# A change to a kernel

A Trainium2 kernel in raw Bass. Each change is traced through the code before it is run; then its result is given, and at the end why.

## The inputs

From the reference program:

~~~python
D_MODEL = 1024
BATCH = 1
SEQ = 128
DEPTH = 2
DEC_BATCH = 1
DEC_SEQ = 512
PAST_LEN = 128
GRID_W = 64
HEAD_DIM = 64
N_Q_HEADS = 8
N_KV_HEADS = 2
Q_PER_KV = N_Q_HEADS // N_KV_HEADS
ATTN_W = N_Q_HEADS * HEAD_DIM
KV_W = N_KV_HEADS * HEAD_DIM
WINDOW = 128
BLOCK = 128
ATTN_SCALE = 0.125
ROPE_THETA = 10000.0
NEG = -1e30
RWKV_HEADS = 4
RWKV_W = RWKV_HEADS * HEAD_DIM
DECAY_RANK = 64
ICLR_RANK = 64
GATE_RANK = 128
SHIFT_WIDTH = 3
DECAY_SCALE = 0.6065306597126334
GN_EPS = 64e-5
RWKV_IN_W = 3 * RWKV_W + GATE_RANK + 2 * DECAY_RANK + 2 * ICLR_RANK
RWKV_SPLITS = (RWKV_W, 2 * RWKV_W, 3 * RWKV_W, 3 * RWKV_W + GATE_RANK,
               3 * RWKV_W + GATE_RANK + 2 * DECAY_RANK)
FNET_GROUPS = 4
FNET_W = FNET_GROUPS * HEAD_DIM
MIX_W = ATTN_W + RWKV_W + FNET_W
IN_W = ATTN_W + 2 * KV_W + RWKV_IN_W + FNET_W
IN_SPLITS = (ATTN_W, ATTN_W + KV_W, ATTN_W + 2 * KV_W, ATTN_W + 2 * KV_W + RWKV_IN_W)
D_FF = -(-8 * D_MODEL // (3 * 256)) * 256
RMS_EPS = 1e-6
~~~

The reference program's inputs, by name, type and shape:

~~~text
x_prompt: float32 [1, 128, 1024]
x_sample: float32 [1, 512, 1024]
cache_k: float32 [1, 2, 128, 2, 64]
cache_v: float32 [1, 2, 128, 2, 64]
state_rwkv: float32 [1, 2, 2, 4, 64, 64]
c: float32 [1, 1024]
c_ctx: float32 [1024]
w_ada: float32 [2, 1024, 6144]
b_ada: float32 [2, 6144]
norm_mix_g: float32 [2, 1024]
norm_ffn_g: float32 [2, 1024]
w_in: float32 [2, 1024, 2176]
w_out: float32 [2, 1024, 1024]
attn_sink: float32 [2, 8]
rwkv_shift_w: float32 [2, 3, 1152]
rwkv_w0: float32 [2, 2, 256]
rwkv_w_up: float32 [2, 2, 64, 256]
rwkv_a0: float32 [2, 2, 256]
rwkv_a_up: float32 [2, 2, 64, 256]
rwkv_g_up: float32 [2, 128, 256]
rwkv_k_k: float32 [2, 256]
rwkv_k_a: float32 [2, 256]
rwkv_r_k: float32 [2, 4, 64]
rwkv_ln_g: float32 [2, 256]
rwkv_ln_b: float32 [2, 256]
ffn_w_in: float32 [2, 1024, 5632]
ffn_w_out: float32 [2, 2816, 1024]
norm_final_g: float32 [1024]
~~~

## The kernel

This version passes the check below. Parts that the changes do not touch are left out, as marked.

~~~python
import math
import numpy as np
import concourse.bass as bass
from concourse import mybir
from contextlib import ExitStack
D = 1024
NC_ = 128
NL = 512
T = NL + NC_
DEPTH = 2
KT = D // 128
DFF = 2816
# ... lines 13 to 27 left out
PARTS = ((0, 6), (6, 12), (12, 17), (17, 22))
# ... lines 29 to 32 left out
QW = T // 4
# ... lines 34 to 36 left out
def chunk_order():
    proj = [("rw", i) for i in range(5)] + [("q", 0), ("q", 1), ("k", 0), ("v", 0), ("fn", 0), ("fn", 1)]
    order = [(0, "ada", i) for i in range(4)]
    for l in range(DEPTH):
        ahead = [(l + 1, "ada", i) for i in range(8)] if l + 1 < DEPTH else []
# ... lines 42 to 52 left out
        order += wo[:2] + ahead[:2] + wo[2:3] + ahead[2:4] + wo[3:] + ahead[4:6]
# ... lines 54 to 56 left out
        order += ffn[:1] + ahead[6:] + ffn[1:]
# ... lines 58 to 82 left out
UNITS = split_units()
NUNIT = len(UNITS)
UNIT_OF = {x[0]: n for n, x in enumerate(UNITS)}
NPROJ = UNIT_OF[("out", 0)]
FFN0 = UNIT_OF[("gate", 0)]
# ... lines 88 to 180 left out
    def __init__(self, sem, per_layer, primed=0):
        self.sem, self.per, self.made, self.primed = sem, per_layer, 0, primed
# ... lines 183 to 185 left out
    def upto(self, l, n):
        assert l * self.per + n + self.primed > 0
        return l * self.per + n + self.primed
# ... lines 189 to 194 left out
        self.eng, self.sem, self.n = eng, sem, 0
# ... lines 196 to 201 left out
def build(nc, I, O):
# ... lines 203 to 209 left out
    with ctx:
# ... lines 211 to 235 left out
        mats = sb("mats", [128, 9, 128])
# ... lines 237 to 272 left out
        with ExitStack() as part:
            def sbp(name, shape):
                return part.enter_context(nc.sbuf_tensor(name, shape, f32r))
# ... lines 276 to 283 left out
        h_lo = sbr("h_lo", [128, KT, T])
# ... lines 285 to 296 left out
        ident, swapm, onesD, ones64, mean64 = (mats[:, i, :] for i in range(5))
# ... lines 298 to 312 left out
        rot = mixv(15366, T)
# ... lines 314 to 366 left out
        rate_sq = (e01[:, 0, :], rot)
# ... lines 368 to 376 left out
        ps = [PS[:, i, :] for i in range(8)]
# ... lines 378 to 395 left out
        wh_ready = sig("wh_ready", NUNIT)
        wl_ready = sig("wl_ready", NUNIT, primed=4)
# ... lines 398 to 406 left out
        sq_used = sig("sq_used", 2 * (KT - 1))
        sq_pair = sig("sq_pair", 6)
# ... lines 409 to 494 left out
        def unit_weights(l, u):
# ... lines 496 to 500 left out
            elif u == NPROJ:
                parts = [rows_[:, 0:2, :].rearrange("p a t -> p (a t)")[:, 0:nk * 128].rearrange("p (k c) -> p k c", k=nk)
                         for rows_ in (row_lo[:, 13:15, :], in_lo[:, 4:6, :])]
            else:
                if u < NPROJ:
                    flat = (win0, win1)[u % 2].rearrange("p i c -> p (i c)")
                elif u == FFN0 + 2:
                    flat = wsplit
                elif u < FFN0 + 2 * NPLAIN:
                    flat = UNIT_AT[u % 2]
                else:
                    flat = F2_AT[(u - FFN0 - 2 * NPLAIN) % KT % 3]
# ... lines 513 to 532 left out
        def fast_in(q):
            first, second, left, right = slice(0, 4), slice(4, 8), slice(0, TH), slice(TH, T)
# ... lines 535 to 538 left out
        KK_SUM = [ps[4][:, 128 + QW * t:128 + QW * t + QW] for t in range(2)]
# ... lines 540 to 563 left out
        def _(e):
            e.dma_start(crow[0:8, :], I["c"][0].rearrange("(a p) -> a p", p=128)).then_inc(ld_const, 16)
            e.dma_start(crow[8:16, :], I["c_ctx"].rearrange("(a p) -> a p", p=128)).then_inc(ld_const, 16)
            e.dma_start(mats[:, :, :], I["t_mats"]).then_inc(ld_const, 16)
# ... lines 568 to 592 left out
            for n, (l, kind, i) in enumerate(CHUNKS):
# ... lines 594 to 602 left out
                if n >= SLOTS:
# ... lines 604 to 606 left out
                    elif old[0] == "f1" and old[1] >= NPLAIN:
# ... lines 608 to 618 left out
                elif kind == "rw":
                    w_ = 256 if i < 4 else 128
                    e.dma_start(dst[:, :, 0:w_], src(I["w_in"], 768 + 256 * i, w_)).then_inc(done, 16)
                elif kind == "q":
# ... lines 623 to 626 left out
                elif kind in ("k", "v", "fn"):
                    c0 = {"k": 512, "v": 640, "fn": 1920 + 128 * i}[kind]
                    e.dma_start(dst[:, :, 0:128], src(I["w_in"], c0, 128)).then_inc(done, 16)
                elif kind == "wo":
# ... lines 631 to 634 left out
                                    wo[l, 256 * g:256 * g + 256, c0:c0 + 256].rearrange(
                                        "(k p) c -> p k c", p=64)).then_inc(done, 16)
                    e.dma_start(dst[:, 4:8, :], wo[l, 512:1024, c0:c0 + 256].rearrange(
                        "(k p) c -> p k c", p=128)).then_inc(done, 16)
                elif kind == "f1":
                    for g in range(2):
                        e.dma_start(dst[:, :, 128 * g:128 * g + 128],
                                    src(I["ffn_w_in"], DFF * g + 128 * i, 128)).then_inc(done, 16)
                else:
                    a, b = PARTS[i // 4]
                    c0 = 256 * (i % 4)
                    e.dma_start(ring[:, sl, 0:(b - a) * 256].rearrange("p (k c) -> p k c", k=b - a),
                                I["ffn_w_out"][l, 128 * a:128 * b, c0:c0 + 256].rearrange(
                                    "(k p) c -> p k c", p=128)).then_inc(done, 16)
            e.wait_ge(sp_done.sem, sp_done.upto(DEPTH - 1, 7 * NFAST))
            e.dma_start(grow, I["norm_final_g"].partition_broadcast(128)).then_inc(ld_grow, 16)
            for t in range(5):
                e.wait_ge(y_act if t % 2 else y_dve, t // 2 + 1)
                dst = O["y_s"][0, 128 * t:128 * t + 128, :] if t < 4 else O["y_p"][0]
                e.dma_start(dst, xo[:, t, :]).then_inc(y_stored, 16)
            e.wait_ge(y_stored, 80)
        @block.gpsimd
        def _(e):
            own = Own(e, pool_own)
            nc.gpsimd.memset(eps[:, 0:1], RMS_EPS).then_inc(mn_zero, 1)
            nc.gpsimd.memset(eps[:, 1:2], 1e-12).then_inc(mn_zero, 1)
            nc.gpsimd.memset(eps[:, 2:3], GN_EPS).then_inc(mn_zero, 1)
            nc.gpsimd.memset(ones[:, :], 1.0).then_inc(mn_zero, 1)
            nc.gpsimd.memset(csil[:, :, :], 0.0).then_inc(mn_zero, 1)
            params(e, 0)
            e.wait_ge(mn_zero, 5)
            e.wait_ge(xT_ps, 11)
            for l in range(DEPTH):
                def weight_low(u):
# ... lines 669 to 676 stand in the diff
                    e.dma_start(attmask[:, :], I["t_attmask"]).then_inc(ld_tab, 16)
                    e.dma_start(reset[:, :], I["t_reset"]).then_inc(ld_tab, 16)
                layer_before(e, l)
                nc.gpsimd.memset(raw[:, :, 0:1], 0.0)
                nc.gpsimd.memset(raw[:, :, 513:514], 0.0)
                nc.gpsimd.memset(raw[:, :, 642:643], 0.0).then_inc(pads_zero(), 1)
                def rate_raw(t):
                    e.wait_ge(conv_out.sem, conv_out.upto(l, 4))
                    nc.gpsimd.tensor_scalar(rate[t], ush[:, 2 + t, :], par[:, PR_KK + t:PR_KK + t + 1], None,
                                            MUL).then_inc(kk_raw(), 1)
                def bonus_raw(t):
                    nc.gpsimd.tensor_tensor(bon[t], ush[:, t, :], ush[:, 2 + t, :], MUL).then_inc(rk_raw(), 1)
                def bonus_weighted(t):
                    e.wait_ge(rk_raw.sem, rk_raw.upto(l, t + 1))
                    nc.gpsimd.tensor_scalar(bon[t], bon[t], par[:, PR_RK + t:PR_RK + t + 1], None,
# ... lines 692 to 698 stand in the diff
                        kind(t)
                e.wait_ge(ld_rope.sem, ld_rope.upto(l, 16))
                for r in range(5):
                    weight_low(UNIT_OF[("q", 2)] + r)
                    dst = qt[:, r, 0:NL] if r < 4 else kt[:, 0:NL]
                    e.wait_ge(rot_raw.sem, rot_raw.upto(l, r + 1))
                    nc.gpsimd.tensor_tensor(dst, raw[:, r % 2, 0:NL], rope[:, 0, :], MUL).then_inc(rot_cos(), 1)
                weight_low(NPROJ - 1)
                for t in range(2):
                    bonus_weighted(t)
                taken(e, l, ("kvT", 0))
                e.dma_start(O["new_k"][0, l].rearrange("s h d -> s (h d)"), kvout[:, :]).then_inc(kv_stored(16), 16)
                e.dma_start(O["new_v"][0, l].rearrange("s h d -> s (h d)"), vtok[:, 512:640]).then_inc(kv_stored(16), 16)
                def state_in(t):
                    e.wait_ge(s0_ps.sem, s0_ps.upto(l, 2 * t))
                    for d in range(2):
                        for g in range(2):
                            e.dma_start(s0in[0:64, d, 64 * g:64 * g + 64],
                                        I["state_rwkv"][0, l, d, 2 * t + g]).then_inc(ld_state[t](16), 16)
                def unit_diagonals(g):
                    for n, (p, ht, d, t) in enumerate(GROUPS[g]):
                        e.wait_ge(lp_sb.sem, lp_sb.upto(l, 4 * g + n + 1))
                        nc.gpsimd.tensor_tensor(E1D[p], LP[p][:, :, BA, :],
                                                eye64[:, :].unsqueeze(1).to_broadcast([128, 2, 64]), ADD).then_inc(
                                                    diag_sb(), 1)
                    for n, (p, ht, d, t) in enumerate(GROUPS[g]):
                        e.wait_ge(left_sb.sem, left_sb.upto(l, 24 * g + n + 1))
                        nc.gpsimd.tensor_tensor(D2[p][:, 1, :, :], D2[p][:, 0, :, :],
                                                eye64[:, :].unsqueeze(1).to_broadcast([128, 2, 64]), ADD).then_inc(
                                                    unit_sb(), 1)
                state_in(0)
                unit_diagonals(0)
                state_in(1)
                for g in range(1, 4):
# ... lines 733 to 740 left out
                def add_squares(la, which, k):
                    e.wait_ge(sq_ready.sem, sq_ready.upto(la, which * KT + k + 1))
                    nc.gpsimd.tensor_tensor(sq[:, 1, :], sq[:, 1, :], sq[:, 0, :], ADD).then_inc(sq_pair(), 1)
                for u in range(NPROJ, FFN0):
                    weight_low(u)
                    k = u - NPROJ - 2
# ... lines 747 to 750 left out
                for u in range(FFN0, NUNIT):
                    weight_low(u)
# ... lines 753 to 756 left out
        def _(e):
# ... lines 758 to 772 left out
            def quarters(out, w, k, n, v):
                for c in range(4):
                    last = mm(out[32 * c:32 * c + 32, 0:QW], w, v[:, QW * c:QW * c + QW], start=(k == 0), stop=(k == n - 1))
                return last
            def spread(lat, cx, v):
                for at, n, c in ((0, QW, 0), (QW, QW, 1), (2 * QW, QW, 2), (3 * QW, NL - 3 * QW, 3), (NL, NC_, 3)):
                    w = mats[:, 5 + c, :]
                    out = cx[:, at - NL:at - NL + n] if at >= NL else lat[:, at:at + n]
                    last = mm(out, w, v[:, at - QW * c:at - QW * c + n], start=True, stop=True)
                return last
            for l in range(DEPTH):
# ... lines 784 to 787 left out
                def chunk(name, of=None):
                    key = (l if of is None else of,) + name
# ... lines 790 to 794 left out
                def norm_part(la, which, k):
# ... lines 796 to 799 left out
                    done = sq_used if k < KT - 1 else nsum_ready
                    quarters(ps[5], onesD[:, 0:32], k, KT, sq[:, k % 2, :]).then_inc(
                        done(), 1)
                def pair_part(which, k):
                    if k < KT - 2 and k not in PAIR_ENDS:
                        return
                    la = l if which else l + 1
                    if k in PAIR_ENDS:
                        e.wait_ge(sq_pair.sem, sq_pair.upto(l, (0 if which else 3) + k // 2 + 1))
                        quarters(ps[5], onesD[:, 0:32], k - 1, KT, sq[:, 1, :]).then_inc(sq_used(2), 2)
                    else:
                        norm_part(la, which, k)
                def last_part(k):
                    if k in PAIR_ENDS:
                        e.wait_ge(sq_pair.sem, sq_pair.upto(l, 3 + k // 2 + 1))
                    else:
                        e.wait_ge(sq_ready.sem, sq_ready.upto(DEPTH, k + 1))
                    if k in PAIR_ENDS or k >= KT - 2:
                        for at, c0, step in ((0, 0, 128), (128, NL, 0)):
                            for c in range(4):
                                last = mm(ps[5][32 * c:32 * c + 32, at:at + 128], onesD[:, 0:32],
                                          sq[:, k % 2, c0 + step * c:c0 + step * c + 128],
                                          start=(k == 1 and at == 0), stop=(k == KT - 1), skip_group_check=True)
                        last.then_inc((sq_used if k < KT - 1 else nsum_ready).sem, 2 if k in PAIR_ENDS else 1)
                    if k >= 1:
                        e.wait_ge(xo_sb, k)
                    for t in range(5):
                        out = ps[4 + 2 * (k % 2)][:, 128 * t:128 * t + 128] if t < 4 else ps[7][:, 0:128]
                        last = tr(out, x[:, k, 128 * t:128 * t + 128], ident)
                    last.then_inc(xo_ps, 1)
                def warm(n, bank=6):
                    for _ in range(n):
                        mm(ps[bank][:, 0:256], ident, mats[:, 0:2, :], start=True, stop=True)
                def inverse(which):
                    lat, cx = begin(("inv", which))
                    e.wait_ge(rms_inv.sem, rms_inv.upto(l, which + 1))
# ... lines 836 to 843 stand in the diff
                    if j >= 2:
                        e.wait_ge(mrow_sb.sem, mrow_sb.upto(la, j - 1))
                    bank = ps[6 + j % 2]
                    w = [chunk(("ada", 2 * j + i), la)[:, 0:2048].rearrange("p (k c) -> p k c", k=KT) for i in range(2)]
                    for k in range(KT):
                        for c in range(4):
                            last = mm(bank[32 * c:32 * c + 32, 0:128], csil[:, k, :],
                                      w[c // 2][:, k, 128 * (c % 2):128 * (c % 2) + 128],
                                      start=(k == 0), stop=(k == KT - 1))
                    last.then_inc(ada_done(2), 2)
                def ada_cols(j, la):
                    e.wait_ge(mrow_sb.sem, mrow_sb.upto(la, j + 1))
                    bank, at = (ps[4], 8 * ADA_BLOCK[j]) if j < 4 else (ps[5], 8 * j) if j < 11 else (ps[7], 256)
                    last = mm(bank[:, at:at + 8], mrow[:, :],
                              ident.rearrange("p (g s) -> p g s", g=4)[:, :, 0:2], start=True, stop=True)
                    last.then_inc(mcol_ps(), 1)
                def unit(u, order, total, first=0):
                    name, ck, g, nk = UNITS[u]
                    if first == 0:
                        begin(name)
                        e.wait_ge(wl_ready.sem, wl_ready.upto(l, u + 1))
                    i, lat, cx = acc_item(name)
                    which = 0 if u < NPROJ else 1
                    hi, lo = ((in_hi, in_lo) if which == 0 else (h_hi, h_lo)) if name[0] != "f2" else (hid_hi, hid_lo)
                    if name[0] == "out":
                        hi, lo = row_hi, row_lo
                    w_hi, w_lo = unit_weights(l, u)[2:]
                    for n, (k, p) in enumerate(order, first):
                        if u in (0, FFN0) and p == 0:
                            e.wait_ge(h_ready.sem, h_ready.upto(l, which * KT + k + 1))
                        if u in (0, FFN0) and p == 2:
                            e.wait_ge(hl_ready.sem, hl_ready.upto(l, which * KT + k + 1))
                        if name[:2] == ("f2", 0) and p == 0:
                            e.wait_ge(hid_split.sem, hid_split.upto(l, PARTS[name[2]][0] + k + 1))
                        if u == NPROJ and p == 0:
                            e.wait_ge(row_high.sem, row_high.upto(l, ROW_AT[k] + 1))
                        if u == NPROJ and p == 2:
                            e.wait_ge(row_low.sem, row_low.upto(l, ROW_AT[k] + 1))
                        w = (w_lo if p == 1 else w_hi)[:, k, :]
                        v = (lo[:, ROW_LO[k], :] if lo is row_lo else lo[:, k, :]) if p == 2 else (
                            hi[k] if hi is row_hi else hi[:, k, :])
# ... lines 885 to 925 left out
                if l == 0:
# ... lines 927 to 931 left out
                    ada_rows(0, l)
# ... lines 933 to 935 left out
                    ada_rows(1, l)
                    inverse(0)
                    ada_cols(1, l)
                    warm(8)
# ... lines 940 to 946 left out
                if l > 0:
                    warm(4)
                if l > 0:
                    inverse(0)
                warm(4, 3 if l > 0 else 6)
                if l > 0:
                    first_two(0)
                else:
                    for k0 in (0, KT // 2):
# ... lines 956 to 959 left out
                        if k0 == 0:
                            ada_rows(2, l)
                            ada_rows(3, l)
# ... lines 963 to 968 left out
                ada_rows(4, l)
                for m in range(2, 9):
                    whole(UNIT_OF[("rw", m)])
                    if m % 2 == 0:
                        ada_cols(3 + m // 2, l)
                    if m % 2 == 1:
                        ada_rows(4 + m // 2, l)
# ... lines 976 to 981 left out
                whole(UNIT_OF[("q", 0)])
                whole(UNIT_OF[("q", 1)])
# ... lines 984 to 986 left out
                whole(UNIT_OF[("q", 2)])
                swap(1)
                whole(UNIT_OF[("q", 3)])
                swap(2)
                whole(UNIT_OF[("k", 0)])
                swap(3)
                whole(UNIT_OF[("v", 0)])
                swap(4)
                whole(UNIT_OF[("fn", 0)])
# ... lines 996 to 1000 left out
                ada_rows(8, l)
                fn1 = [(k, 2) for k in range(KT)] + [(k, p) for k in range(KT) for p in range(2)]
                unit(UNIT_OF[("fn", 1)], fn1[:KT], 3 * KT).then_inc(lo_read(), 1)
                ada_cols(8, l)
                unit(UNIT_OF[("fn", 1)], fn1[KT:14], 3 * KT, KT)
                e.wait_ge(kk_inv.sem, kk_inv.upto(l, 2))
                for t in range(2):
                    spread(*KINV[t], rate_sq[t][:, 0:QW]).then_inc(kinv_ps(), 1)
                unit(UNIT_OF[("fn", 1)], fn1[14:20], 3 * KT, 14)
# ... lines 1010 to 1013 left out
                unit(UNIT_OF[("fn", 1)], fn1[20:], 3 * KT, 20)
# ... lines 1015 to 1023 left out
                ada_rows(9, l)
# ... lines 1025 to 1053 left out
                ada_rows(10, l)
# ... lines 1055 to 1067 left out
                rows_of = (slice(0, 64), slice(64, 128))
# ... lines 1069 to 1072 left out
                def products(g, n):
# ... lines 1074 to 1076 left out
                    tiles = [(hd, rows_of[hd], rows_of[ck], rows_of[1 - ck],
                              slice(128 * t + 64 * ck, 128 * t + 64 * ck + 64)) for ck in range(2) for hd in range(2)]
# ... lines 1079 to 1085 left out
                def token_tiles(g, n):
# ... lines 1087 to 1092 left out
                    c = slice(128 * t, 128 * t + 128)
# ... lines 1094 to 1098 left out
                def score_products(m):
                    b, j = ATT[m]
                    at = 0
                    for kind, t, nt in key_runs(b):
                        w = 128 * nt
                        for g in range(2):
                            r = slice(64 * g, 64 * g + 64)
# ... lines 1106 to 1110 left out
                def attention(first, last_pair, items_before, scored, then):
# ... lines 1112 to 1147 left out
                    for m in range(first, last_pair + 2):
                        if m < last_pair and m >= first + scored:
                            scores(m)
                        if m == first == NATT_A:
                            ada_rows(11, l)
# ... lines 1153 to 1177 left out
                def recurrence(first, last_group, items_before, pairs_before):
# ... lines 1179 to 1193 left out
                    for g in range(first, last_group):
# ... lines 1195 to 1223 left out
                        def sides(there, i):
                            hd, ck, cs, os = halves[i]
                            return hd, (os if there else cs), cs, slice(64 * hd, 64 * hd + 64)
# ... lines 1227 to 1329 left out
                        def quads(n):
                            p, ht, d, t = group[n]
                            e.wait_ge(ug_sb.sem, ug_sb.upto(l, base + n + 1))
                            tiles = [(rows_of[hd], hd, ps[2 * p + ck], rows_of[ck], slice(64 * hd, 64 * hd + 64))
# ... lines 1334 to 1351 left out
                        for i, (p, ht, d, t, hf, ck) in enumerate(chain_steps(group)):
# ... lines 1353 to 1357 left out
                            if need is None and g == CTX_GROUP:
                                e.wait_ge(ctx_zero.sem, ctx_zero.upto(l, 1))
                            elif need is None:
# ... lines 1361 to 1383 left out
                            if g == len(GROUPS) - 1 and i in (6, 7):
                                e.wait_ge(y_sb.sem, y_sb.upto(l, base + 2))
                                unit(NPROJ, early[2 * (i - 6):2 * (i - 5)], 3 * KT, 2 * (i - 6))
# ... lines 1387 to 1391 left out
                ahead = l + 1 if l + 1 < DEPTH else None
# ... lines 1393 to 1397 left out
                for t in range(2):
                    lat, cx = post_begin(("mean", t))
                    both(lat, cx, mean64, 0, 1, ush[:, 2 + t, :]).then_inc(post_ready(), 1)
                unit(NPROJ, early[in_chain:n0], 3 * KT, in_chain)
                for t in range(2):
                    lat, cx = post_begin(("var", t))
                    e.wait_ge(ysq_ready.sem, ysq_ready.upto(l, t + 1))
                    quarters(lat, mean64[:, 48:80], 0, 1, e01[:, t, :]).then_inc(post_ready(), 1)
                unit(NPROJ, early[n0:], 3 * KT, n0)
                unit(NPROJ + 1, early[:n1], 3 * KT)
                for t in range(2):
                    lat, cx = post_begin(("vinv", t))
                    e.wait_ge(var_inv.sem, var_inv.upto(l, t + 1))
                    spread(lat, cx, e01[:, t, 0:QW]).then_inc(post_ready(), 1)
                for a, b, t in ((n1, n2, 0), (n2, n3, 1), (n3, len(early), None)):
                    unit(NPROJ + 1, early[a:b], 3 * KT, a)
                    if t is not None:
                        lat, cx = post_begin(("g", t))
                        both(lat, cx, lora[:, 2, 128 * t:128 * t + 128], 0, 1, ush[:, 6, :]).then_inc(post_ready(), 1)
                post_taken(e, l, ("g", 0))
                post_taken(e, l, ("g", 1))
                if ahead:
                    ada_rows(0, ahead)
                unit(NPROJ, late, 3 * KT, len(early))
                unit(NPROJ + 1, late, 3 * KT, len(early))
                for m in range(2, KT):
                    unit(NPROJ + m, early + late, 3 * KT)
                    pair_part(1, m - 2)
                    if ahead and m == 3:
                        ada_cols(0, ahead)
                        ada_rows(1, ahead)
                    if ahead and m == 5:
                        ada_cols(1, ahead)
                        ada_rows(2, ahead)
# ... lines 1432 to 1442 stand in the diff
                if ahead:
                    ada_cols(3, ahead)
                for u in range(FFN0 + 2, FFN0 + 2 * NPLAIN):
                    whole(u)
                for part in range(len(PARTS)):
                    for si in fast_pairs(part):
                        for q in range(7):
                            product(si, q)
                    for m in range(KT):
                        whole(UNIT_OF[("f2", m, part)])
                        if part == len(PARTS) - 1 and m > 0:
                            if ahead:
                                pair_part(0, m - 1)
                            else:
                                last_part(m - 1)
                if ahead:
                    warm(4)
                    pair_part(0, KT - 1)
                else:
                    last_part(KT - 1)
            e.wait_ge(root_done.sem, root_done.upto(DEPTH, 1))
            mm(ps[5][:, 256:260], rot[:, 0:128], mats[:, 5:9, 0], start=True, stop=True)
            mm(ps[5][:, 260:261], rot[:, 128:256], mats[:, 5, 0:1], start=True, stop=True).then_inc(rcol_ps, 1)
        @block.scalar
        def _(e):
            act = nc.scalar.activation
            e.wait_ge(c_ready, 1)
            act(csil_s[:, :], cvec[:, 0:16], ACT.Sigmoid).then_inc(c_ready, 1)
            for t in range(5):
                e.wait_ge(xT_ps, 2 * t + 2)
                act(x[:, 0:4, 128 * t:128 * t + 128], ps[4][:, :].rearrange("p (k t) -> p k t", k=4),
# ... lines 1474 to 1481 stand in the diff
            def norm_root(l, which):
                e.wait_ge(nsum_ready.sem, nsum_ready.upto(l, which + 1))
                act(rot[:, 0:QW], ps[5][:, 0:QW], ACT.Sqrt, bias=eps[:, 0:1]).then_inc(
                    root_done(), 1)
            def first_shift():
                for k in range(KT):
                    e.wait_ge(h_scaled.sem, h_scaled.upto(0, k + 1))
                    for s, (a, b) in enumerate(STREAMS):
                        last = act(in_hi[:, k, a:b], h[:, k, a:b], ACT.Identity, bias=mod[:, k, s:s + 1])
                    last.then_inc(h_ready(), 1)
            def norm_affine(l, which, k, dst):
                e.wait_ge(h_scaled.sem, h_scaled.upto(l, which * KT + k + 1))
                for s, (a, b) in enumerate(STREAMS):
                    last = act(dst[:, k, a:b], h[:, k, a:b], ACT.Identity, bias=mod[:, 24 * which + k, s:s + 1],
                               scale=gain[:, which, k, s:s + 1])
                return last
            def norm_high(l, which):
                dst = h_hi if which else in_hi
                def rounded(k):
                    e.wait_ge(h_full.sem, h_full.upto(l, which * (KT - DIRECT) + k - DIRECT + 1))
                    act(dst[:, k, :], h[:, k, :], ACT.Copy).then_inc(h_ready(), 1)
                for k in range(DIRECT):
                    norm_affine(l, which, k, dst).then_inc(h_ready(), 1)
                for k in range(DIRECT, KT):
                    norm_affine(l, which, k, h).then_inc(h_full(), 1)
                    if k > DIRECT:
                        rounded(k - 1)
                rounded(KT - 1)
            for q_ in range(2):
                e.wait_ge(xT_sb[q_], 5)
            for l in range(DEPTH):
                def ready(name):
                    i, lat, cx = acc_item(name)
                    e.wait_ge(acc_ready.sem, acc_ready.upto(l, i + 1))
                    return acc_free[i % 2], lat, cx
                layer_before(e, l)
                if l == 0:
                    for k in range(0, KT, 2):
                        if k >= 2:
                            e.wait_ge(sq_used.sem, sq_used.upto(0, k - 1))
                        act(sq[:, 0, :], x[:, k, :], ACT.Square).then_inc(sq_first[0], 1)
                norm_root(l, 0)
                if l > 0:
                    free, lat, cx = ready(("small", 0))
                    act(par[:, :], lat[:, 0:NPR], ACT.Copy).then_inc(free(), 1)
                    taken(e, l, ("small", 0))
                    act(omka[:, :], par[:, PR_KA:PR_KA + 2], ACT.Copy, scale=-1.0, bias=1.0).then_inc(par_ready(), 1)
                def weight_high(u, of=None):
                    name = UNITS[u][0]
                    if name[0] == "f2":
                        _, m, part = name
                        if m == 0:
                            e.wait_ge(bl_ready.sem, bl_ready.upto(l, 7 * fast_pairs(part)[-1] + S4_ + 1))
                        elif m < 3:
# ... lines 1536 to 1542 stand in the diff
                    act(hi, raw_w, ACT.Copy).then_inc(wh_ready(), 1)
                if l == 0:
                    weight_high(0)
                    weight_high(1)
                if l == 0:
                    first_shift()
                else:
                    norm_high(l, 0)
                e.wait_ge(pads_zero.sem, pads_zero.upto(l, 1))
                def ada_rows(j, la):
                    e.wait_ge(ada_done.sem, ada_done.upto(la, 2 * j + 2))
# ... lines 1554 to 1560 stand in the diff
                    act(raw[:, m % 2, 1:TH + 1], lat[:, 0:TH], ACT.Copy)
                    act(raw[:, m % 2, TH + 1:NL + 1], cx[:, 0:NL - TH], ACT.Copy)
                    act(raw[:, m % 2, NL + 2:T + 2], cx[:, NL - TH:TH], ACT.Copy)
                    w1 = par[:, PR_SHIFT + 9 + m:PR_SHIFT + 10 + m]
                    act(ush[:, m, 0:TH], lat[:, 0:TH], ACT.Copy, scale=w1)
                    act(ush[:, m, TH:T], cx[:, 0:TH], ACT.Copy, scale=w1).then_inc(free(), 1)
                    if m % 2 == 1:
                        ada_rows(4 + m // 2, l)
                def lora_sigmoid(kind, t):
                    for d in range(2):
                        if (kind, t) == ("a", 0):
                            e.wait_ge(a0_ps.sem, a0_ps.upto(l, d + 1))
                            free, (lat, cx) = a0_taken, KINV[d]
                        else:
                            free, lat, cx = ready((kind, t, d))
                        at = (PR_W0 if kind == "w" else PR_A0) + 2 * d + t
                        bias = par[:, at:at + 1]
                        dst = rate_at[t][:, d, :] if kind == "w" else h[:, 6 + d, :] if t == 0 else a1[:, d, :]
                        if (kind, t) == ("a", 1):
                            ready((kind, t, 1))
                        act(dst[:, 0:NL], lat[:, :], ACT.Sigmoid, bias=bias)
                        act(dst[:, NL:T], cx[:, 0:NC_], ACT.Sigmoid, bias=bias).then_inc(free(), 1)
                for r, name in enumerate((("q", 0), ("q", 1), ("q", 2), ("q", 3), ("k", 0))):
                    weight_high(UNIT_OF[name] + 2)
                    free, lat, cx = ready(name)
                    sc = 0.125 if r < 4 else 1.0
                    dst = qt[:, r, NL:T] if r < 4 else kt[:, NL:T]
                    if r < 2:
                        e.wait_ge(conv_out.sem, conv_out.upto(l, 9))
                    else:
                        e.wait_ge(rot_cos.sem, rot_cos.upto(l, r - 1))
                        e.wait_ge(swap_ps.sem, swap_ps.upto(l, r - 1))
                    act(raw[:, r % 2, 0:TH], lat[:, 0:TH], ACT.Copy, scale=sc)
                    act(raw[:, r % 2, TH:NL], cx[:, 0:NL - TH], ACT.Copy, scale=sc).then_inc(rot_raw(), 1)
# ... lines 1595 to 1600 left out
                weight_high(UNIT_OF[("v", 0)] + 2)
# ... lines 1602 to 1618 left out
                for t in range(2):
                    act(rate_sq[t][:, 0:QW], KK_SUM[t], ACT.Sqrt, bias=eps[:, 1:2]).then_inc(kk_root(), 1)
                ada_rows(8, l)
# ... lines 1622 to 1660 left out
                ada_rows(9, l)
                lora_sigmoid("w", 1)
                lora_sigmoid("a", 1)
                ada_rows(10, l)
# ... lines 1665 to 1674 left out
                def attention(first, last_pair):
# ... lines 1676 to 1692 left out
                    for m in range(first, last_pair + 1):
                        if m < last_pair:
                            pexp(m)
                        if m == first == NATT_A:
                            ada_rows(11, l)
# ... lines 1698 to 1702 left out
                def recurrence(first, last_group):
                    for g in range(first, last_group):
# ... lines 1705 to 1730 left out
                        def left_copy(rnd, n):
# ... lines 1732 to 1738 left out
                            elif rnd <= 3:
                                act((None, W_, W1)[rnd - 1][p], ps[2 * p][:, 0:128].rearrange("p (h t) -> p h t", h=2),
                                    ACT.Copy).then_inc(left_sb(), 1)
                            elif rnd <= 5:
# ... lines 1743 to 1763 left out
                        if g == 3:
                            row_split(ROW_EARLY[2])
                            row_split(ROW_EARLY[3])
                            weight_high(NPROJ)
# ... lines 1768 to 1771 left out
                weight_high(NPROJ + 1)
                weight_high(NPROJ + 2)
# ... lines 1774 to 1776 left out
                for t in range(2):
                    i, lat, cx = post_item(("var", t))
                    e.wait_ge(post_ready.sem, post_ready.upto(l, i + 1))
                    act(e01[:, t, 0:QW], lat[:, 0:QW], ACT.Sqrt, bias=eps[:, 2:3]).then_inc(post_free[i % 2](), 1)
                ahead = l + 1 if l + 1 < DEPTH else None
# ... lines 1782 to 1784 left out
                if ahead:
                    ada_rows(0, ahead)
                for k in range(KT):
                    if 0 < k and k + 2 < KT:
                        weight_high(NPROJ + k + 2)
                    elif k == KT - 1:
                        weight_high(FFN0)
                    taken(e, l, ("out", k))
                    norm_square(l, 1, k)
                    if ahead and k in (3, 5):
                        ada_rows(k // 2, ahead)
# ... lines 1796 to 1798 left out
                weight_high(FFN0 + 1)
                if ahead:
                    ada_rows(3, ahead)
                e.wait_ge(kv_stored.sem, kv_stored.upto(l, 32))
                norm_high(l, 1)
                weight_high(FFN0 + 2)
# ... lines 1805 to 1815 left out
                def block_high(si, q):
# ... lines 1817 to 1820 left out
                    elif part == 0 and n > 0:
                        e.wait_ge(acc_ready.sem, acc_ready.upto(l, ITEM_AT[("gate" if n < 3 else "up", 1)] + 1))
                    elif part > 0 and n < 2:
                        e.wait_ge(sp_done.sem, sp_done.upto(l, 7 * si))
                    elif part > 0:
                        e.wait_ge(acc_ready.sem, acc_ready.upto(l, ITEM_AT[("f2", 5 if n == 2 else 7, part - 1)] + 1))
                    n_ring, raw_b = fast_raw(l, si, q)
                    if n_ring is None:
# ... lines 1829 to 1850 left out
                weight_high(FFN0 + 3)
# ... lines 1852 to 1857 left out
                sum_high(S3_)
                sum_high(A22)
                block_high(0, 3)
                for part in range(len(PARTS)):
                    f2 = UNIT_OF[("f2", 0, part)]
                    final = part == len(PARTS) - 1
                    for si in fast_pairs(part):
                        ends = si == fast_pairs(part)[-1]
                        own_x, tile = ps[6 + si % 2], si + NPLAIN - PARTS[part][0]
                        if si >= 2:
                            e.wait_ge(hid_split.sem, hid_split.upto(l, si + 1))
                        product_copy(si, A11, E1[si % 2], own_x)
                        if si > fast_pairs(part)[0]:
                            pair_high(si - 1, tile - 1)
                        if si == 0:
                            block_high(0, 4)
                        block_ahead(si, A11, 5)
                        block_ahead(si, A12, 5)
                        left_or_right_silu(si, 1, E1[si % 2])
                        e.wait_ge(hid_split.sem, hid_split.upto(l, NPLAIN + si))
                        product_copy(si, S2_, E2, own_x)
                        block_ahead(si, S2_, 5)
                        product_copy(si, S1_, G5[:, :], ps[5])
                        block_ahead(si, S1_, 5)
                        if ends:
                            weight_high(f2)
                        block_ahead(si, S3_, 5)
                        block_ahead(si, S4_, 5)
                        left_or_right_silu(si, 3, E2)
                        block_ahead(si, A22, 5)
                    pair_high(si, tile)
                    weight_high(f2 + 1)
                    if final:
                        load_root_table()
                    for m in range(KT):
                        if m + 2 < KT:
                            weight_high(f2 + m + 2)
                        elif final and ahead:
                            weight_high(m + 2 - KT, ahead)
# ... lines 1897 to 1902 stand in the diff
            e.wait_ge(nsum_ready.sem, nsum_ready.upto(DEPTH, 1))
            act(rot[:, 0:256], ps[5][:, 0:256], ACT.Sqrt, bias=eps[:, 0:1]).then_inc(root_done.sem, 1)
            e.wait_ge(rcol_sb, 1)
            e.wait_ge(xo_sb, KT)
            for t in (1, 3):
                act(xo[:, t, :], xo[:, t, :], ACT.Copy, scale=rcol[:, t:t + 1]).then_inc(y_act, 1)
        @block.vector
        def _(e):
            own = Own(e, dve_own)
            V = nc.vector
            for s in signals.values():
                if s.primed:
                    e.sem_inc(s.sem, s.primed)
            e.wait_ge(xT_ps, 1)
            V.tensor_copy(cvec[:, :], ps[6][:, 0:16]).then_inc(c_ready, 1)
            e.wait_ge(mn_zero, 5)
            e.wait_ge(c_ready, 2)
            V.tensor_tensor(csil[:, :, 0:2].rearrange("p k s -> p s k"), cvec[:, 0:16].rearrange("p (s k) -> p s k", s=2),
                            csil_s.rearrange("p (s k) -> p s k", s=2), MUL).then_inc(c_ready, 1)
            V.tensor_tensor(eye64[:, :], ident[:, 0:64], ident[:, 64:128], ADD)
            for t in range(5):
                e.wait_ge(xT_ps, 2 * t + 3)
                V.tensor_copy(x[:, 4:8, 128 * t:128 * t + 128],
                              ps[5][:, :].rearrange("p (k t) -> p k t", k=4)).then_inc(xT_sb[1], 1)
            def gains(l, which, part=0):
                k = slice(0, KT) if which else slice(4 * part, 4 * part + 4)
                n = 24 * which + 8
                g = par[:, (PR_NMIX, PR_NFFN)[which]:(PR_NMIX, PR_NFFN)[which] + 8][:, k].unsqueeze(2).to_broadcast(
                    [128, k.stop - k.start, 2])
                V.scalar_tensor_tensor(gain[:, which, k, :], mod[:, n + k.start:n + k.stop, :], 1.0, g,
                                       ADD, MUL).then_inc(gain_ready(), 1)
                e.wait_ge(gain_ready.sem, gain_ready.upto(l, 3 if which else part + 1))
            def mod_half(l, part):
                e.wait_ge(mcol_ps.sem, mcol_ps.upto(l, 2 * part + 2))
# ... lines 1937 to 1942 left out
            def norm_inverse(l, which):
                e.wait_ge(root_done.sem, root_done.upto(l, which + 1))
                V.reciprocal(rot[:, 0:QW], rot[:, 0:QW]).then_inc(rms_inv(), 1)
# ... lines 1946 to 2001 left out
            for k in range(1, KT, 2):
                if k >= 2:
                    e.wait_ge(sq_used.sem, sq_used.upto(0, k - 1))
# ... lines 2005 to 2007 left out
            for l in range(DEPTH):
# ... lines 2009 to 2051 left out
                def rope_row(r):
# ... lines 2053 to 2055 left out
                    V.tensor_tensor(rot[:, 0:NL], ps[6 + r % 2], rope[:, 1, :], MUL).then_inc(swap_read(), 1)
                    e.wait_ge(swap_read.sem, swap_read.upto(l, r + 1))
                    e.wait_ge(rot_cos.sem, rot_cos.upto(l, r + 1))
                    V.tensor_tensor(dst, dst, rot[:, 0:NL], ADD).then_inc(rot_done(), 1)
                def chunks(v):
                    return v.rearrange("p a (c t) -> p (a c) t", t=CH)
                def prep(t, step):
# ... lines 2063 to 2073 left out
                    elif step == "backward":
                        own.after(V.tensor_tensor_scan(sums[:, 1, :], reset[:, :], rates[:, 1, :], 0.0, MUL, ADD))
                    elif step == 1:
# ... lines 2077 to 2080 left out
                    elif step == 2:
                        own.after(V.tensor_copy(mid_[:, 1, :].unsqueeze(2), c1[:, :, 32:33]))
                    elif step == 3:
# ... lines 2084 to 2086 left out
                    elif step == 4:
                        own.after(V.tensor_tensor(mid_[:, 1, :], mid_[:, 1, :], end_[:, 1, :], ADD))
                        V.tensor_tensor(end_, end_, mid_, SUB).then_inc(cum_ready(), 1)
                    elif step == 5:
# ... lines 2091 to 2096 left out
                    elif step == 6:
                        own.after(V.tensor_scalar(k_, a_, par[:, PR_KA + t:PR_KA + t + 1], omka[:, t:t + 1], MUL, ADD))
                    elif step == 7:
                        own.after(V.tensor_tensor(k_, k_, ush[:, 2 + t:3 + t, :].to_broadcast([128, 2, T]), MUL))
                    elif step == 8:
                        own.after(V.tensor_tensor(a_, a_, H[:, 4:6, :], MUL))
                    elif step == 9:
                        own.after(V.tensor_tensor(H[:, K_:K_ + 2, :], H[:, 4:6, :], k_, MUL))
                    elif step == 10:
# ... lines 2106 to 2109 left out
                    elif step == 11:
                        for d, (to, of, at, edge) in enumerate(((slice(1, CH), slice(0, CH - 1), slice(1, CH), 0),
                                                                (slice(0, CH - 1), slice(1, CH), slice(0, CH - 1), CH - 1))):
                            out = H[:, A_ + d, :].rearrange("p (c t) -> p c t", t=CH)
                            full = H[:, R_ + d, :].rearrange("p (c t) -> p c t", t=CH)
                            V.tensor_tensor(out[:, :, to], full[:, :, of], by_chunk[:, :, at], MUL)
                            own.after(V.tensor_tensor(out[:, :, edge:edge + 1], back[:, d, :].unsqueeze(2),
                                                      by_chunk[:, :, edge:edge + 1], MUL))
                    elif step == 12:
                        V.tensor_tensor(H[:, R_:R_ + 2, :], H[:, R_:R_ + 2, :],
                                        ush[:, t:t + 1, :].to_broadcast([128, 2, T]), MUL).then_inc(ar_done(), 1)
                def rate_inverse(t):
                    e.wait_ge(kk_root.sem, kk_root.upto(l, t + 1))
                    V.reciprocal(rate_sq[t][:, 0:QW], rate_sq[t][:, 0:QW]).then_inc(kk_inv(), 1)
# ... lines 2124 to 2222 left out
                def recurrence(first, last_group):
                    for g in range(first, last_group):
# ... lines 2225 to 2237 left out
                        def right_copy(rnd, n):
# ... lines 2239 to 2246 left out
                            elif rnd in (2, 6):
# ... lines 2248 to 2254 left out
                        for rnd in range(2, 7):
# ... lines 2256 to 2265 left out
                            elif g == 3:
                                row_lower(ROW_EARLY[0])
                            elif g == 4:
# ... lines 2269 to 2273 left out
                        elif g == 3:
                            row_lower(ROW_EARLY[1])
                        elif g == 4:
                            row_lower(ROW_EARLY[3])
                            row_lower(ROW_EARLY[4])
                        def chain_factors(n):
                            p, ht, d, t = group[n]
                            e.wait_ge(qmn_ps.sem, qmn_ps.upto(l, base + n + 1))
                            c = slice(128 * t, 128 * t + 128)
# ... lines 2283 to 2295 left out
                        for i, (p, ht, d, t, hf, ck) in enumerate(steps):
# ... lines 2297 to 2311 left out
                            c = slice(128 * t, 128 * t + 128)
# ... lines 2313 to 2338 left out
                for t in range(2):
                    y = ush[:, 2 + t, :]
                    post_taken(e, l, ("var", t))
                    V.reciprocal(e01[:, t, 0:QW], e01[:, t, 0:QW]).then_inc(var_inv(), 1)
# ... lines 2343 to 2358 left out
                def turned(k):
                    e.wait_ge(ld_grow, 16)
                    e.wait_ge(xo_ps, k + 1)
                    c = slice(128 * k, 128 * k + 128)
# ... lines 2363 to 2502 left out
def tables():
    out = {}
    p = np.arange(128)
    mats = np.zeros((128, 9, 128), np.float32)
    mats[p, 0, p] = 1.0
    mats[p, 1, p ^ 16] = 1.0
    mats[:, 2, :] = 1.0 / D
    same_head = (p[:, None] // HD) == (p[None, :] // HD)
    mats[:, 3, :] = same_head
    mats[:, 4, :] = same_head / float(HD)
    for c in range(4):
        mats[32 * c, 5 + c, 0:HD] = 1.0
        mats[32 * c + 16, 5 + c, HD:128] = 1.0
    out["t_mats"] = mats
# ... lines 2517 to 2537 left out
    for g in range(2):
        o = slice(HD * g, HD * g + HD)
# ... lines 2540 to 2565 left out
    arrays, I, O = {}, {}, {}
# ... lines 2567 to 2569 left out
        I[name] = nc.dram_tensor("in_" + name, a.shape, f32, kind="ExternalInput").ap()
# ... lines 2571 to 2575 left out
~~~

## The check

Each version is built for the chip and then run in the instruction-level simulator with its race detector on. The run must end, and the outputs must be finite and agree with the reference within bounds. A version can fail by a data race, a semaphore race, a deadlock, NaN or inf, wrong values, a read of memory that it has not written, or a refusal by the build. The simulator fills memory that was never written with NaN and refuses most reads of bytes that still belong to an earlier tile. The race detector takes semaphore waits and drains, with what follows from them, as order. Queue order serves between TensorE's matmuls and transposes, except in the row-tile case below; on another engine it does not order a compute instruction's write after an earlier compute instruction's read, whatever the distance. It also counts as data races, when nothing orders them, two engines on one PSUM bank and 32-partition quadrant, reads included; two matmuls from different row tiles of one tiling mode into one bank and quadrant; and two Pool instructions in which different Q7 cores both read or both write the same 16 partitions, the cores being counted from each operand's start partition. A wait on an engine's compute instruction covers its earlier compute instructions. Most reads of SBUF or PSUM bytes last written under another tensor's name are refused, padding included.

## Change 1, to the kernel above

~~~diff
--- before.py
+++ after.py
@@ -669,8 +669,8 @@
                     _, raw_w, hi, lo = unit_weights(l, u)
                     e.wait_ge(wh_ready.sem, wh_ready.upto(l, u + 1))
                     nc.gpsimd.tensor_tensor(lo, raw_w, hi, SUB).then_inc(wl_ready(), 1)
-                weight_low(0)
-                weight_low(1)
+                for u in range(2 if l == 0 else 4):
+                    weight_low(u)
                 if l == 0:
                     e.dma_start(masks[:, :, :], I["t_masks"]).then_inc(ld_tab, 16)
                     e.dma_start(near[:, :, :, :], I["t_near"]).then_inc(ld_tab, 16)
@@ -692,7 +692,7 @@
                                             MUL).then_inc(rk_prod(), 1)
                 between = {UNIT_OF[("rw", 7)]: (rate_raw, 0), UNIT_OF[("rw", 8)]: (rate_raw, 1),
                            UNIT_OF[("q", 0)]: (bonus_raw, 0), UNIT_OF[("q", 1)]: (bonus_raw, 1)}
-                for u in range(2, UNIT_OF[("q", 2)]):
+                for u in range(2 if l == 0 else 4, UNIT_OF[("q", 2)]):
                     weight_low(u)
                     if u in between:
                         kind, t = between[u]
@@ -836,8 +836,9 @@
                     if l == 0 and which == 0:
                         spread(*FIRST_INV, rot[:, 0:QW]).then_inc(acc_ready(), 1)
                         return
-                    for c in range(4):
-                        last = mm(ps[5 + c // 2][:, QW * (c % 2):QW * (c % 2) + QW], mats[:, 5 + c, :], rot[:, 0:QW],
+                    for c in (0, 2, 1, 3):
+                        r = slice(64 * (c // 2), 64 * (c // 2) + 64)
+                        last = mm(ps[5 + c // 2][:, QW * (c % 2):QW * (c % 2) + QW], mats[r, 5 + c, :], rot[r, 0:QW],
                                   start=True, stop=True)
                     last.then_inc(acc_ready(), 1)
                 def ada_rows(j, la):
@@ -1432,11 +1433,14 @@
                 pair_part(1, KT - 2)
                 if ahead:
                     ada_cols(2, ahead)
-                    ada_rows(3, ahead)
+                    warm(2)
                 else:
                     warm(4)
                 pair_part(1, KT - 1)
-                warm(3)
+                if ahead:
+                    ada_rows(3, ahead)
+                else:
+                    warm(3)
                 inverse(1)
                 warm(4, 3)
                 first_two(FFN0)
@@ -1474,8 +1478,11 @@
                     ACT.Copy).then_inc(xT_sb[0], 1)
             e.wait_ge(mn_zero, 5)
             def norm_square(l, which, k):
-                if k >= 2:
-                    e.wait_ge(sq_used.sem, sq_used.upto(l, which * (KT - 1) + k - 1))
+                if k % 2:
+                    if k >= 2:
+                        e.wait_ge(sq_used.sem, sq_used.upto(l, which * (KT - 1) + k - 1))
+                elif k >= 2:
+                    e.wait_ge(sq_pair.sem, sq_pair.upto(l if which else l - 1, (0 if which else 3) + k // 2))
                 act(sq[:, k % 2, :], x[:, k, :], ACT.Square).then_inc(sq_ready() if l < DEPTH else sq_ready.sem, 1)
             def load_root_table():
                 act(root_table[:, :], eps[:, 0:1], ACT.Sqrt)
@@ -1536,7 +1543,7 @@
                             e.wait_ge(sp_done.sem, sp_done.upto(l, 7 * (fast_pairs(part)[-1] + 1)))
                         else:
                             e.wait_ge(acc_ready.sem, acc_ready.upto(l, ITEM_AT[("f2", m - 3, part)] + 1))
-                    elif u >= 2 and u not in (NPROJ + 2, FFN0 + 2):
+                    elif u >= 2 and u not in (NPROJ + 2, FFN0 + 2) and of is None:
                         e.wait_ge(acc_ready.sem, acc_ready.upto(l, ITEM_AT[UNITS[u - 2][0]] + 1))
                     key, raw_w, hi, lo = unit_weights(l if of is None else of, u)
                     landed(e, key)
@@ -1554,7 +1561,8 @@
                     e.wait_ge(mcol_ps.sem, mcol_ps.upto(la, j))
                     act(mrow[:, :], ps[6 + j % 2][:, 0:128], ACT.Copy).then_inc(mrow_sb(), 1)
                 for m in range(9):
-                    weight_high(m + 2)
+                    if l == 0 or m >= 2:
+                        weight_high(m + 2)
                     free, lat, cx = ready(("rw", m))
                     if m >= 2:
                         e.wait_ge(conv_out.sem, conv_out.upto(l, m - 1))
@@ -1897,6 +1905,8 @@
                         if final:
                             taken(e, l, ("f2", m, part))
                             norm_square(l + 1, 0, m)
+                        if final and ahead and m >= KT - 2:
+                            weight_high(m + 4 - KT, ahead)
                     if not final:
                         for n in range(5):
                             block_high(FAST[part + 1], n)
~~~

### Trace

1. Hunks in order.
- H1, Pool: `weight_low` runs for units 0..1 in layer 0 and 0..3 in layer 1; `wh_ready`, `wl_ready`.
- H2, Pool: the later loop starts at 2 or 4 to match.
- H3, PE `inverse`: order c = 0, 2, 1, 3; operands become `mats[r, 5 + c, :]` and `rot[r, 0:QW]`, 64 partitions; banks `ps[5]`, `ps[6]`; `acc_ready`.
- H4, PE: `ada_rows(3, ahead)` moves after `pair_part(1, KT - 1)`, with `warm(2)` in its old place; banks 6, 7; `ada_done`.
- H5, ACT `norm_square`: even k waits on `sq_pair` in place of `sq_used`; buffer `sq`.
- H6, ACT `weight_high`: the `acc_ready` wait is skipped when `of` is given.
- H7, ACT: `weight_high(2)` and `(3)` are skipped in layer 1.
- H8, ACT: `weight_high(2, ahead)` and `(3, ahead)` are issued at m = 6, 7 of the last f2 part; `win0`, `win1`.

2. H3, values. QW = 640 // 4 = 160.
- c=0: partitions 0..63, output `ps[5][:, 0:160]`.
- c=2: partitions 64..127, output `ps[6][:, 0:160]`.
- c=1: partitions 0..63, output `ps[5][:, 160:320]`.
- c=3: partitions 64..127, output `ps[6][:, 160:320]`.

`mats[32 * c, 5 + c, 0:HD]` and `mats[32 * c + 16, 5 + c, HD:128]` give the nonzero rows: 0/16, 32/48, 64/80, 96/112. Each pair lies inside its slice r, so only zero rows are dropped. Both operands start at partition 0 or 64, and the Trainium skill, TensorE: Matmul & The Clock Gate, gives 0/32/64/96 as the row tile positions; it also warns that the tile position must match the operands' start partition, which holds since `mats` and `rot` use the same r. `rot[:, 0:QW]` is written by `V.reciprocal` and awaited through `rms_inv`.

3. H3, row tiles. Do two row tiles of the 64-row mode write one bank? Row tile 0 writes only bank 5 and row tile 64 only bank 6. The neighbours before are `warm` (bank 6, 128 rows), `quarters` (bank 5, `onesD[:, 0:32]`, 128 rows) or `ada_rows(3)` (bank 7, 128 rows). Afterwards comes `warm(4, 3)` into bank 3. These use another tiling mode, and the check counts only row tiles of one mode. `last` is c=3 in the other row tile; a wait on it covers the earlier three by the check's rule. This hunk closes.

4. H1, H2, H7, H8, counts of `wh_ready`. Layer 0's tail: `m + 2 < 8` holds for m = 0..5. At m=6 ACT issues `weight_high(0, ahead)` and then the new `weight_high(2, ahead)` (6 + 4 − 8 = 2). At m=7 it issues `weight_high(1, ahead)` and then `weight_high(3, ahead)`. With N = NUNIT:
- N+1 is unit 0, N+2 is unit 2, N+3 is unit 1, N+4 is unit 3.

Layer 1 skips units 2 and 3 (m = 0, 1) and resumes with unit 4 at N+5. The total per layer stays N. The order of units 1 and 2 is swapped against the index the consumer uses.

5. Consumer. Pool in layer 1: `e.wait_ge(wh_ready.sem, wh_ready.upto(l, u + 1))`, then `tensor_tensor(lo, raw_w, hi, SUB)`.
- u=0 waits N+1: unit 0's copy, correct.
- u=1 waits N+2: that is unit 2's copy. Unit 1's `act(hi, raw_w, ACT.Copy)` is issued later and gives N+3.
- u=2 waits N+3, which covers unit 2. u=3 waits N+4, correct.

Does another wait order `weight_low(1)` after unit 1's copy? Between `weight_low(0)` and `weight_low(1)` Pool has only this wait. The latest earlier Pool waits are `wh_ready` for layer 0's units and `sq_ready` in `add_squares`. The highest `sq_ready` value possible belongs to `norm_square(l + 1, 0, 7)`, and the pairs read `sq[:, 0, :]` and `sq[:, 1, :]` for six `sq_pair` increments, three per norm, so k = 1, 3, 5. Its call site is left out. The square for k=5 is issued at m=5, before unit 1's copy at m=7. Nothing printed orders the ACT write of unit 1's `hi` with the Pool read of it. The DMA of unit 1's `raw_w` is awaited by `landed(e, key)` on ACT at m=7, also after N+2, unless it shares a chunk with an earlier unit. PE's `wl_ready.upto(1, 2)` inherits the same gap.

6. Does the gap open in time as well? Between N+2 and N+3 ACT executes `taken(e, l, ("f2", 7, part))` only after unit 1's copy, so the copy follows N+2 closely, apart from `landed`. Pool's read and ACT's write then overlap or nearly do. The detector goes by semaphore order, so the pair is unordered on every schedule: a data race at the start of layer 1.

7. H6 with H8, buffer reuse. `flat = (win0, win1)[u % 2]` for `u < NPROJ` gives unit 2 the buffer of unit 0 and unit 3 that of unit 1. The removed wait `acc_ready.upto(l, ITEM_AT[UNITS[u - 2][0]] + 1)` held unit 2's copy until PE had used unit 0. Now unit 2's copy follows unit 0's on ACT with only `taken` and `norm_square` between them. Lines 496 to 500, a branch before `elif u == NPROJ`, are left out and may give units 0 and 1 another place. If they do not, unit 2's write overlaps unit 0's `hi` against Pool's read at N+1: a second race. The finding of step 5 does not depend on it.

8. H5. With which=1, k=2 waits `sq_pair.upto(l, 1)`, k=4 waits 2, k=6 waits 3: the adds at k = 1, 3, 5, which read `sq[:, 0, :]`. With which=0 and l+1 = 1, the values are `upto(0, 4)`, 5, 6; with l+1 = 2 they are 6+4 = 10, 11, 12. These match PE's `3 + k // 2 + 1` for k = 1, 3, 5. PE reads `sq[:, 0, :]` only at k=6, after the square. Odd k: which=1, k=3 waits `sq_used` 7+2 = 9, the pair at k=1 adding 2 to 7; k=5 waits 11; k=7 waits 13, the pair at k=5. Each frees `sq[:, 1, :]`. k=0 and k=1 have no wait in either version, and the k=6 read of the previous norm precedes many awaited PE results. The hunk closes on these counts.

9. H4. `ada_rows(3, ahead)` waits `mrow_sb.upto(la, 2)` and writes `ps[7]` (6 + 3 % 2). ACT's `ada_rows(3, ahead)` waits `ada_done.upto(la, 8)` after the squares loop. PE reaches it after `pair_part(1, 7)`, which needs only the k=7 square, issued earlier on ACT, so no cycle forms. `inverse(1)` needs `norm_root(l, 1)`, which is not printed between the loop and ACT's `ada_rows(3)` (lines 1796 to 1798 are left out); PE issues `ada_rows(3)` before `inverse(1)` in any case. `warm(2)` writes bank 6, last read by ACT in `ada_rows(2, ahead)`; `ada_cols(2, ahead)` just before waits `mrow_sb.upto(la, 3)`, which is that copy. Bank 7's latest earlier user in the out units is `ada_rows(1, ahead)`, whose copy by ACT `mrow_sb.upto(la, 2)` covers, and the write now comes later than before.

10. Weighing. H3, H4 and H5 close on printed lines. The first fault certain on every schedule is step 5: `weight_low(1)` of layer 1 waits for N+2, which unit 2's copy supplies, while unit 1's `hi` is written at N+3. The buffer reuse of step 7 is possible and is also a data race. No cycle of waits was found, and each `wh_ready` value comes from one in-order ACT stream, so a semaphore race is less likely. The forecast is a data race on the unit weight buffer at the start of layer 1.

Verdict before the run: it fails with a data race (chance of passing: 7 in 100).

### Result

The version failed with a data race.

~~~text
RaceCondition: Single-core race (core 0)
READ(h_lo) without proper synchronization with prior op WRITE(h_lo) which is Activation instruction #810, but this READ is only synchronized with Activation instructions through #809.
Prior Instruction I-19416 : ACT Activation wait:S[w_ready3]>=480 out=[dt.float32r@h_lo_set+2560:[[5120, 128], [1, 1024]]] in=[dt.float32@ring_set+6272:[[8192, 128], [256, 8], [1, 128]], 0, 1, 0] func=ActivationFunctionType.Copy  update:S[wh_ready]++1
Current Instruction I-789 :  PL TensorTensor wait:S[wh_ready]>=63 out=[dt.float32r@h_lo_set+3584:[[5120, 128], [1, 1024]]] in=[dt.float32@ring_set+6272:[[8192, 128], [256, 8], [1, 128]], dt.float32r@h_lo_set+2560:[[5120, 128], [1, 1024]]] op=AluOpType.subtract  update:S[wl_ready]++1
~~~

## Trying a fix

Step 5 of the trace found this fault. Pool #789 is `weight_low(1)` of layer 1: it waits for `wh_ready` 63, NUNIT + 2, and reads `h_lo`. That count comes from unit 2's copy; ACT #810, unit 1's copy, increments one later. Copies must go out in unit order 0, 1, 2, 3.

~~~diff
--- before.py
+++ after.py
@@ -1906,6 +1906,7 @@
                             taken(e, l, ("f2", m, part))
                             norm_square(l + 1, 0, m)
-                        if final and ahead and m >= KT - 2:
-                            weight_high(m + 4 - KT, ahead)
+                        if final and ahead and m == KT - 1:
+                            weight_high(2, ahead)
+                            weight_high(3, ahead)
                     if not final:
                         for n in range(5):
~~~

Unit 1 is now copied before unit 2, so units 0 to 3 give NUNIT + 1 to NUNIT + 4, as Pool waits, and the total per layer is unchanged. Unit 2's copy also moves behind the wait for the last f2 item, which can only help buffer reuse. The message puts unit 1 in `h_lo`, so units 2 and 3 likely have `win0` and `win1` to themselves. A hidden race on those buffers, or on `sq`, remains the main risk. Chance of passing: 84 in 100.

The patched version passed the check.

The patch cures the fault: layer 1's copies go out in unit order, with no added wait. It gives up one early slot: unit 2's copy moves from m = 6 to m = 7, behind the square for k = 7, and unit 3's stays at m = 7. The place of units 2 and 3 in `win0` and `win1` was a guess at left-out lines. The patched version was not run on a chip, and no run tested another hunk alone.

## Why change 1 failed

A count names no producer: `wh_ready.upto(l, u + 1)` stands for unit u's copy only while ScalarE issues the copies in unit order, and a wait covers ScalarE's stream only up to the instruction it reaches. Before the change units 0 and 1 were copied in layer 0's last f2 part and units 2 and 3 in layer 1's `for m in range(9)`, so the order held.

A chip could be harmed: the Trainium skill, Trainium Architecture — The Big Picture, says engines synchronize only through semaphores, so Pool can subtract a stale `hi` (not run).

The trace in hindsight. Steps 4 and 5 decided it, and they hold.

Step 6 stands: unit 1's copy is the next ScalarE instruction after N+2, as #809 and #810 show, and its one wait in the message, `w_ready3>=480`, fits `landed`.

Step 7's second race rested on left-out lines. The message has unit 1's `hi` in `h_lo`, so units 0 and 1 likely have another place there. The patched version still skips that wait with `of` given, and no such race was reported. Steps 5, 8 and 9 also leaned on left-out lines. The pass raised no objection to the changes in steps 2, 3, 8 and 9, in the simulator only.

To carry over. When producer calls that increment a counting semaphore are moved earlier, list the increments in issue order and match each consumer's `upto(l, u + 1)` to the item that really supplies that count. Unless another wait or an explicit drain orders the two, such as a wait that the supplying engine itself made first, that item must be the one the consumer needs or, where that one is a compute instruction, a compute instruction issued after it on the same engine: unit 2's wait for N+3 was met by unit 1's copy and was still safe. Equal totals per layer do not show that the order is right.
